# A change to a kernel

A Trainium2 kernel in raw Bass. Each change is traced through the code before it is run; then its result is given, and at the end why.

## The inputs

From the reference program:

~~~python
D_MODEL = 1024
BATCH = 1
SEQ = 512
DEPTH = 1
N_HEADS_A = 8
HEAD_DIM = 64
WIDTH_A = N_HEADS_A * HEAD_DIM
KV_RANK = 128
IDX_HEADS = 8
IDX_DIM = 64
TOPK_MAX = 256
N_HEADS_B = 8
WIDTH_B = N_HEADS_B * HEAD_DIM
BLOCK_Q = 128
N_BUCKETS = 32
MAX_EXACT = N_BUCKETS // 2
MAX_DISTANCE = 128
ATTN_SCALE = HEAD_DIM ** -0.5
IDX_SCALE = (IDX_HEADS ** -0.5) * (IDX_DIM ** -0.5)
N_GROUPS = 4
EXPERTS_PER_GROUP = 8
N_EXPERTS = N_GROUPS * EXPERTS_PER_GROUP
D_EXPERT = 256
TOP_K_INNER = 2
PLE_DIM = 256
EPS = 1e-6
_COLS = [
    ("q_a", WIDTH_A),
    ("c_kv", KV_RANK),
    ("q_idx", IDX_HEADS * IDX_DIM),
    ("k_idx", IDX_DIM),
    ("w_idx", IDX_HEADS),
    ("qkv_b", 3 * WIDTH_B),
    ("gate_a", D_MODEL),
    ("gate_b", D_MODEL),
]
IN_COLS = sum(c for _, c in _COLS)
DEPTH_2 = 2
N_META = 16
N_EVEN = (DEPTH_2 + 1) // 2
N_ODD = DEPTH_2 // 2
LRU_WIDTH = D_MODEL // 2
LRU_HEADS = 4
LRU_HEAD_DIM = LRU_WIDTH // LRU_HEADS
CONV_WIDTH = 4
LRU_C = 8.0
MLA_V = 64
def setup_inputs(seed=0):
    out = dict(first_inputs(seed))
    for name, value in second_inputs(seed + 1).items():
        if name != "x":
            out[name + "_2"] = value
    return out
def setup_inputs(seed=0):
    import zlib
    import numpy as np
    out = dict(_drawn_inputs(seed))
    spreads = {}
    factors = {'kv_norm': 2.809,
     'b_r1': 7.657,
     'b_r2': 6.272,
     'ple_norm': 5.872,
     'ev_conv_b_2': 27.248,
     'ev_b_rg_a_2': 200.0,
     'ev_b_rg_x_2': 200.0,
     'ev_q_norm_g_2': 8.0,
     'ev_kv_norm_g_2': 8.0,
     'ev_w_rg_a_2': 32.384,
     'ev_lru_lambda_2': 23.232,
     'ev_conv_w_2': 8.0,
     'ev_w_rg_x_2': 8.0}
    for name, (base, spread) in spreads.items():
        noise = np.random.default_rng([zlib.crc32(name.encode()), seed]).standard_normal(out[name].shape)
        drawn = base * np.exp(spread * noise) if base else spread * noise
        out[name] = jnp.asarray(drawn.astype(out[name].dtype))
    for name, factor in factors.items():
        out[name] = (out[name] * factor).astype(out[name].dtype)
    return out
~~~

## The kernel

This version passes the check below. Parts that the changes do not touch are left out, as marked.

~~~python
import math
from contextlib import ExitStack, contextmanager
import numpy as np
import concourse.bass as bass
from concourse import mybir
F32 = mybir.dt.float32
F32R = mybir.dt.float32r
ALU = mybir.AluOpType
ACT = mybir.ActivationFunctionType
AX = mybir.AxisListType.X
ds = bass.ds
P = 128
D = 1024
DT = D // P
SEQ = 512
META = 16
T2 = SEQ + META
HALF = T2 // 2
QT = SEQ // P
# ... lines 20 to 32 left out
RET_HEADS = 4
# ... lines 34 to 45 left out
PAIRED = TOP_K * SEQ
PAIR_T = PAIRED // P
WINDOWS = (PAIRED - EXPERTS) // P + EXPERTS
WIDE = PAIRED + P
TAB = WINDOWS + 1
# ... lines 51 to 64 left out
TOK2 = [(0, META)] + [(META + P * i, P) for i in range(QT)]
BIAS_W = SEQ + P
class Waits:
    def __init__(self, eng, sems):
        self.eng, self.sems = eng, sems
        self.base, self.local, self.per, self.i = {}, {}, {}, None
    def value(self, name, back=0):
        at = self.base.get(name, 0) + self.local.get(name, 0) - back
        return at if self.i is None or not self.per.get(name) else self.i * self.per[name] + at
# ... lines 74 to 79 stand in the diff
    def until(self, name, back=0):
        if self.base.get(name, 0) + self.local.get(name, 0) > back:
            self.eng.wait_ge(self.sems[name], self.value(name, back))
    @contextmanager
    def loop(self, times, **per):
        for n, k in self.local.items():
            self.base[n] = self.base.get(n, 0) + k
        self.local, self.per = {}, per
        with self.eng.Fori(0, times) as i:
            self.i = i
            yield i
        self.i = None
        assert {n: k for n, k in self.local.items() if k} == {n: k for n, k in per.items() if k}, (self.local, per)
        for n, k in per.items():
            self.base[n] = self.base.get(n, 0) + k * times
        self.local, self.per = {}, {}
class Stop(Exception):
    pass
def build(nc, a, stop=None, dump=None):
# ... lines 99 to 102 left out
    with ctx:
        def sb(name, shape):
            return ctx.enter_context(nc.sbuf_tensor(name, shape, F32))
        with nc.sbuf_tensor("area", [P, 34688], F32) as AREA:
# ... lines 107 to 109 left out
        HN = sb("normed", [P, DT, T2])
        RING = sb("weights", [P, SLOTS, D])
        V = sb("vectors", [P, N_VEC])
        CM = sb("matrices", [P, 5, P])
        R = sb("rstd", [P, T2])
        ps = ctx.enter_context(nc.psum_tensor("ps", [P, 8, 512], F32))
        IDENT, ONES, FLIP, NTRI, NONES = (CM[:, j] for j in range(5))
        def area(off, *shape):
            n = int(np.prod(shape))
            assert off + n <= 34688, (off, n)
            v = AREA[:, off:off + n]
            if len(shape) == 2:
                v = v.rearrange("p (a b) -> p a b", a=shape[0])
            if len(shape) == 3:
                v = v.rearrange("p (a b c) -> p a b c", a=shape[0], b=shape[1])
            return v
# ... lines 126 to 159 left out
        SLOT, COLUMN = area(1408, 2, QT), area(1416, 2)
        DIAGS = area(1424, 2, P)
# ... lines 162 to 164 left out
        HTOK, PICK = area(6144, QT, D), area(10240, QT, PAIRED)
# ... lines 166 to 171 left out
        IOTA = area(33664, PAIRED)
        PAIR_TMP = area(2048, PAIRED)
        WTAB = ctx.enter_context(nc.sbuf_tensor("windows", [P, 2 * TAB], mybir.dt.int32))[0:1]
        N2 = T2
        PG, PREC = area(0, 4, N2), area(2112, 4, N2 + 3)
        PQ, PKV, KPE, KPW = area(4236, 2, N2), area(5292, N2), area(5820, N2), area(6348, N2)
        XC, RA, RX = area(6876, 4, N2), area(8988, 4, N2), area(11100, 4, N2)
        QN, QP, QW, KN = area(13212, 4, N2), area(15324, 4, N2), area(17436, 4, N2), area(19548, 4, N2)
        V2 = area(21660, 5, 512)
        Y2 = area(24220, 8, N2)
        GELU = area(26332, 4, N2)
        LRU_T = area(2112, 4, N2)
        MASKW, ROPE_C, ROPE_S = area(28444, N2), area(28972, N2), area(29500, N2)
        LG2 = [area(30028, N2), area(30556, N2)]
        EX2 = [area(31084, N2), area(31612, N2)]
        PT2 = [area(32140, 5, P), area(32780, 5, P)]
        DG2 = [area(33420, P), area(33548, P)]
        SQN, SQP, SKN, SV2 = area(6876, N2), area(7404, N2), area(7932, N2), area(4236, 5, P)
# ... lines 190 to 192 left out
        FH, FL = part(0, 16, N2), part(8448, 16, N2)
        XH, XL = part(16896, DT, N2), part(21120, DT, N2)
        IN_MLP, IN_ODD = ([[part(off + D * j, D) for j in range(2)], [part(off + D * (2 + j), D) for j in range(2)]]
                          for off in (25344, 22912))
        XHO, XLO = part(4224, DT, N2), part(8448, DT, N2)
        RK, RV, RG = area(0, 8, N2), area(4224, 5, 2048), area(14464, 16, N2)
        SRK, SRV, RSC = area(22912, 2, N2), area(23968, 5, 512), area(26528, 1808)
        ROPED = area(27008, 2, N2)
        RSC_OFF = [0, 528, 1040, 1424, 1680]
        DECAY, COS, SIN = area(28336, 4, N2), area(30448, N2), area(30976, N2)
        ROT, RSQ = area(30448, 4, N2), area(32560, 4, N2)
        names = """x_in consts norm_sq norm_sum norm_sd norm_out ctr act_ops dve_ops pool_ops
            tile_done act_evac dve_evac chunk_begun rel_done rel_sb rel_used score_sum score_cut score_mask
            bias_vec bias_dram bias_rows bias_flip small_in logits smax expd diag tr pt o_done o_evac staged
            z_done soft sp sp_masked c_done a_raw a_masked merged flip_done
# ... lines 208 to 214 stand in the diff
        B1 = slice(META, T2)
        XA, HA = X[:, :, B1], HN[:, :, B1]
        def vec(name, j=0):
            return V[:, VEC_AT[name] + j:VEC_AT[name] + j + 1]
        def halves(bank):
            return ps[:, bank:bank + 2, 0:HALF]
# ... lines 221 to 224 left out
        def _(sp):
# ... lines 226 to 229 left out
            sp.dma_start(X[:, :, 0:META], a["meta"]).then_inc(S["meta_in"], 16)
# ... lines 231 to 253 left out
            w.wait("table")
# ... lines 255 to 282 left out
        def _(pe):
# ... lines 284 to 305 left out
            def take_parts(place):
                n = chunk["base"] + chunk["local"]
                chunk["local"] += 1
                w.wait("w_lo")
# ... lines 310 to 313 left out
            def begin_stage(evac, nb=4):
                w.until("act_evac")
                w.until("dve_evac")
                stage.update(n=0, evac=evac, nb=nb)
            def bank():
                n = stage["n"]
                stage["n"] += 1
                if n >= stage["nb"] or w.i is not None:
                    w.until(stage["evac"], stage["nb"] - 1)
                w.count(stage["evac"])
                return n % stage["nb"]
            def linear(rhs, wt, fresh=False):
                b = bank()
                for k in range(DT):
                    if fresh:
                        w.wait("norm_out")
                    ins = mm(ps[:, b], wt[:, k], rhs(k), start=k == 0, stop=k == DT - 1)
# ... lines 331 to 340 stand in the diff
                ins.then_inc(S["norm_sum"], 1)
            def body():
                pe.wait_ge(S["consts"], 32)
                norm_sum(8, SEQ, 7, lambda t: HN[:, t])
                hn = lambda k: HA[:, k]
                begin_stage("act_evac")
                for n in range(6):
                    linear(hn, take(), fresh=n == 0)
                w.wait("small_in", 16)
                w.count("dve_evac", 2)
                b = 2
                w.until("act_evac", 3)
# ... lines 353 to 357 left out
                w.wait("norm_sq")
                mm(ps[:, 7], ONES, R[:, 0:SEQ], start=True, stop=True).then_inc(S["norm_sum"], 1)
# ... lines 360 to 427 left out
                w.wait("merged", DT)
# ... lines 429 to 433 left out
                norm_sum(8, SEQ, 7, lambda t: HN[:, t])
# ... lines 435 to 451 left out
                for t in range(QT + 1):
                    o = ps[:, 6, EXPERTS * t:EXPERTS * t + EXPERTS]
                    for t2 in range(min(t + 1, QT)):
                        ins = mm(o, ONES, PICKED[:, t2], start=t2 == 0, stop=t == QT and t2 == QT - 1)
# ... lines 456 to 465 stand in the diff
                for k in range(DT):
                    for h in range(2):
                        b = bank()
                        for t in range(QT):
# ... lines 470 to 475 stand in the diff
                    for t in range(QT):
                        ins = mm(ps[:, b, P * t:P * t + P], WEIGH[:, t, P * n:P * n + P], IDENT,
                                 is_transpose=True, start=True, stop=True)
                    ins.then_inc(S["tile_done"], 1)
                w.until("act_evac")
# ... lines 481 to 497 left out
                norm_sum(8, SEQ, 7, lambda t: HN[:, t])
# ... lines 499 to 529 left out
                for n in range(8):
                    if n < 4:
                        w.wait("lru_x")
# ... lines 533 to 566 left out
                w.wait("lru_done", 4)
# ... lines 568 to 577 left out
                w.wait("x_lo", 8)
# ... lines 579 to 585 left out
                with pe_loop(2, 8, act_evac=8):
                    for _ in range(8):
                        wt, b = take(), 2 * bank()
                        for j, (c, width) in enumerate(TOK2):
                            o = ps[0:META, b + 1, 0:P] if j == 0 else ps[:, b, P * (j - 1):P * j]
# ... lines 591 to 599 left out
                with pe_loop(2, 8, dve_evac=4):
                    for _ in range(4):
                        linear2([take, take], lambda k: RG[:, k], DT)
# ... lines 603 to 608 left out
            def linear2(chunks, rhs, kts, fresh=None):
                b = 2 * bank()
                for m, wt in enumerate(chunks):
                    if callable(wt):
# ... lines 613 to 619 stand in the diff
                            if k == h == 0:
                                begun(ins)
                ins.then_inc(S["tile_done"], 1)
            def linear2_parts(chunks, high, low, place=IN_MLP):
                b = 2 * bank()
                for m in range(chunks):
                    wh, wl = take_parts(place)
                    for k in range(DT):
                        for h in range(2):
                            for j, (wt, x) in enumerate(((wh, high), (wl, high), (wh, low))):
                                ins = mm(ps[:, b + h, 0:HALF], wt[:, k], x[:, m * DT + k, HALF * h:HALF * h + HALF],
# ... lines 631 to 634 left out
            def layer_norm():
                begin_stage("dve_evac")
                for t in range(DT):
                    for h in range(2):
                        ins = mm(ps[:, 6 + h, 0:HALF], ONES, X[:, t, HALF * h:HALF * h + HALF], start=t == 0, stop=t == DT - 1)
                ins.then_inc(S["norm_sum"], 1)
                norm_sum(8, T2, 6, lambda t: X[:, t])
            def pe_mlp():
                w.wait("ln_out", 8)
                w.wait("x_lo", 8)
# ... lines 645 to 654 left out
            def pe_mla():
                units = [(h, t) for h in range(2) for t in range(5)]
                flat = ps[:, :, :].rearrange("p b c -> p (b c)")
                with w.loop(PAIRS, staged=4, smax=10, diag=10, pt=10, o_evac=1):
                    def logits(u):
# ... lines 660 to 673 left out
                        ins.then_inc(S["logits"], 1)
                    def transposed(u):
# ... lines 676 to 680 left out
                        for j, (kc, kw) in enumerate(TOK2[:t + 1]):
                            o = ps[0:META, 5, 0:width] if j == 0 else ps[:, 4, P * (j - 1):P * j]
                            ins = mm(o, EX2[u % 2][0:width, kc:kc + kw], DG2[u % 2][0:width, 0:width], start=True, stop=True)
                        ins.then_inc(S["tr"], 1)
                    def values(u):
# ... lines 686 to 689 left out
                        o = ps[r, 7, 0:META] if t == 0 else ps[r, 6, P * (t - 1):P * t]
# ... lines 691 to 694 left out
                    w.wait("staged", 4)
                    pe.nop(nofuse=True)
                    logits(0)
                    for u in range(10):
                        if u < 9:
                            logits(u + 1)
                        if u:
                            values(u - 1)
                        transposed(u)
                    w.wait("smax", 2)
                    values(9).then_inc(S["o_done"], 1)
# ... lines 706 to 713 stand in the diff
                        for lo, hi in ((0, min(T2 - c, 512)), (512, T2 - c)):
                            if hi <= lo:
                                continue
                            o = flat[0:kw, 1024 * (j % 2) + lo:1024 * (j % 2) + hi].rearrange("p (a c) -> p a c", a=1)
                            for k in range(2):
# ... lines 719 to 724 stand in the diff
                        for h in range(2):
                            for j, (c, kw) in enumerate(TOK2):
                                lo, hi = max(c, HALF * h), HALF * (h + 1)
                                if lo >= hi:
                                    continue
                                ins = mm(ps[:, 4 + 2 * (v % 2) + h, lo - HALF * h:HALF], SRV[0:kw, j, P * v:P * v + P],
# ... lines 731 to 739 stand in the diff
                    def logits(u):
                        h, t = units[u]
                        r = slice(HD * h, HD * h + HD)
                        if u >= 2:
                            w.wait("smax")
                        mm(ps[:, u % 2, 0:P * (t + 1)], ST1[r, P * t:P * t + P], ST2[r, 0:P * (t + 1)],
                           start=True, stop=True).then_inc(S["logits"], 1)
                    def gate(u):
                        if u % 2 == 0:
                            w.until("dve_evac", 1)
                            w.count("dve_evac")
# ... lines 751 to 772 left out
                    for _ in range(2):
                        w.wait("staged", 3)
# ... lines 775 to 785 left out
            def pe_stick():
                units = [(h, t) for h in range(2) for t in reversed(range(QT))]
                with w.loop(PAIRS, staged=3, sp_masked=8, a_masked=8, a_raw=8, o_evac=1):
# ... lines 789 to 810 left out
                    w.wait("staged", 3)
# ... lines 812 to 861 left out
        def _(act):
            w = Waits(act, S)
            fn = nc.scalar.activation
            def step(ins):
                ins.then_inc(S["act_ops"], 1)
                w.wait("act_ops")
            def squares(n, src, dst, fresh=False):
                nc.scalar.preload_act_table_set("natural_log_exp_and_others")
                for t in range(n):
                    if fresh:
                        w.wait("dve_evac")
                    fn(dst(t), src(t), ACT.Square).then_inc(S["norm_sq"], 1)
            def inverse_deviation(T, dim, eps):
                pv, rv = (ps[:, 7], R[:, 0:SEQ]) if T == SEQ else (halves(6), two(R[:, :]))
                w.wait("norm_sum")
                step(fn(rv, pv, ACT.Ln, scale=1.0 / dim, bias=vec(eps)))
                fn(rv, rv, ACT.Exp, scale=-0.5).then_inc(S["norm_sd"], 1)
# ... lines 879 to 883 left out
            def body():
# ... lines 885 to 900 left out
                fn(BVEC[:, BIAS_W // 2:], ps[0:HEADS, 5, 0:BIAS_W // 2], ACT.Copy).then_inc(S["bias_dram"], 1)
# ... lines 902 to 907 left out
                for h in range(HEADS):
                    w.wait("flip_done")
                    fn(BIAS[:, h], ps[:, 4 + h % 2], ACT.Copy).then_inc(S["bias_flip"], 1)
# ... lines 911 to 950 left out
                w.wait("table")
                w.wait("pad_in")
                def tokens(n, at):
# ... lines 954 to 956 left out
                    fn(XW[n % 2], XS[:, :, ds(first, P)], ACT.Copy).then_inc(S["tokens_in"], 1)
# ... lines 958 to 979 left out
                for n in range(8):
                    w.wait("tile_done")
                    fn(SG2[n % 2], ps[:, 4 + n % 4], ACT.Sigmoid).then_inc(S["sg"], 1)
                    if n >= 1:
                        w.wait("dve_evac")
                        fn(MERGED[:, n - 1], XA[:, n - 1], ACT.Square).then_inc(S["norm_sq"], 1)
                nc.scalar.preload_act_table_set("natural_log_exp_and_others")
                w.wait("dve_evac")
                fn(MERGED[:, 7], XA[:, 7], ACT.Square).then_inc(S["norm_sq"], 1)
# ... lines 989 to 1003 left out
                for j in range(4):
                    w.wait("lru_r")
                    fn(LRU_T[:, j], RA[:, j], ACT.Tanh)
                    fn(RA[:, j], RA[:, j], ACT.Exp, scale=-1.0).then_inc(S["lru_t"], 1)
# ... lines 1008 to 1017 left out
                w.count("tile_done", 8)
# ... lines 1019 to 1027 left out
                for n in range(8):
                    high(use + 8 + n, place=IN_ODD)
                    evac(two(RK[:, n]), halves(2 * (n % 4)), scale=1.0 / 16)
                with w.loop(2, tile_done=8) as i:
                    for n in range(8):
# ... lines 1033 to 1035 left out
                        fn(RG[:, ds(i * 8 + n, 1), :].rearrange("p a (h c) -> p (a h) c", h=2), halves(b), ACT.Silu).then_inc(S["act_evac"], 1)
                with w.loop(2, tile_done=8) as i:
                    for n in range(8):
                        w.wait("tile_done")
                        b = 2 * (n % 4)
# ... lines 1041 to 1047 stand in the diff
                        fn(two(ROT[:, v]), halves(b), ACT.Copy)
                        fn(two(RSQ[:, v]), halves(b), ACT.Square).then_inc(S["ret_used"], 1)
                    w.wait("norm_sum")
                    step(fn(two(R[:, :]), ps[:, 0:2, 0:HALF], ACT.Ln, scale=1.0 / 512, bias=vec("eps2")))
                    fn(R[:, :], R[:, :], ACT.Exp, scale=-0.5).then_inc(S["norm_sd"], 1)
                    w.wait("ret_y")
                at_stop("ret")
                w.count("tile_done", 8)
# ... lines 1056 to 1059 left out
            def copy_first(u, t):
                fn(PT[u % 2][:, 0:t + 1], ps[:, 2 + u % 2, 0:P * (t + 1)].rearrange("p (k c) -> p k c", k=t + 1),
                   ACT.Copy).then_inc(S["pt"], 1)
            def copy_second(u, t):
                width = TOK2[t][1]
                ins = fn(PT2[u % 2][0:META, 0, 0:width], ps[0:META, 5, 0:width], ACT.Copy)
                if t:
                    ins = fn(PT2[u % 2][:, 1:t + 1], ps[:, 4, 0:P * t].rearrange("p (k c) -> p k c", k=t), ACT.Copy)
                ins.then_inc(S["pt"], 1)
            def softmax_pairs(pairs, order, sizes, lg, ex, scale, copy):
                n = len(order)
                with w.loop(pairs, smax=n, tr=n, act_ops=n, o_done=1) as i:
# ... lines 1072 to 1085 left out
                    if copy is copy_first:
                        fn(QA[:, ds(i, 1), :], ps[:, 4:5], ACT.Copy).then_inc(S["o_evac"], 1)
                    else:
                        fn(Y2[:, ds(i + 4, 1), META:], ps[:, 6:7], ACT.Copy)
                        fn(Y2[:, ds(i + 4, 1), 0:META], ps[:, 7:8, 0:META], ACT.Copy).then_inc(S["o_evac"], 1)
            def act_stick():
                units = [(h, t) for h in range(2) for t in reversed(range(QT))]
                nc.scalar.preload_act_table_set("natural_log_exp_and_others")
                with w.loop(PAIRS, z_done=8, act_ops=16, sp=8, c_done=8, o_done=1) as i:
# ... lines 1095 to 1115 left out
                    fn(QB[:, ds(i, 1), :], ps[:, 6:7], ACT.Copy).then_inc(S["o_evac"], 1)
            def act_lru():
# ... lines 1118 to 1120 left out
                for j in range(4):
                    w.wait("lru_r")
                    fn(LRU_T[:, j], LRU_T[:, j], ACT.Sqrt).then_inc(S["lru_t"], 1)
            def layer_norm(kind, l):
                nc.scalar.preload_act_table_set("natural_log_exp_and_others")
                w.count("norm_sum")
                for t in range(DT):
                    w.wait("ln_cent")
                    fn(X[:, t], HN[:, t], ACT.Square).then_inc(S["norm_sq"], 1)
# ... lines 1130 to 1134 left out
                for t in range(DT):
                    w.wait("norm_out")
                    fn(X[:, t], HN[:, t], ACT.Identity, bias=vec(f"ln_{kind}_b", 8 * l + t)).then_inc(S["ln_out"], 1)
                    if kind == "mix" or l == 0:
                        fn((XH if kind == "mix" else XHO)[:, t], HN[:, t], ACT.Identity, bias=vec(f"ln_{kind}_b", 8 * l + t)).then_inc(S["x_hi"], 1)
            def high(n, i=None, place=IN_MLP):
# ... lines 1141 to 1143 left out
                fn(place[0][n % 2], RING[:, n % SLOTS], ACT.Copy).then_inc(S["w_hi"], 1)
# ... lines 1145 to 1169 left out
            except Stop:
                fn(LAM[:, 23:24], V[:, 0:1], ACT.Copy).then_inc(S["xq"], 1)
        @block.vector
        def _(dve):
            w = Waits(dve, S)
            v = nc.vector
            def step(ins, k=1):
                ins.then_inc(S["dve_ops"], 1)
                w.wait("dve_ops", k)
            def bc(x, *shape):
                return x.unsqueeze(2).to_broadcast([P, *shape])
            def rms(n, T, gain, src, dst):
                w.count("norm_sum")
                w.wait("norm_sd")
# ... lines 1184 to 1192 left out
            def layer_norm(kind, l):
                w.wait("norm_sum")
                step(v.tensor_scalar(two(R[:, :]), halves(6), 1.0 / D, None, ALU.mult))
                for t in range(DT):
                    v.tensor_tensor(HN[:, t], X[:, t], R[:, :], ALU.subtract).then_inc(S["ln_cent"], 1)
                w.count("norm_sum")
                w.wait("norm_sd")
# ... lines 1200 to 1202 left out
            def body():
# ... lines 1204 to 1271 left out
                for x, swapped in [(QP[:, j], QW[:, j]) for j in range(4)] + [(KPE, KPW)]:
                    v.tensor_tensor(x, x, ROPE_C, ALU.mult)
                    step(v.tensor_tensor(swapped, swapped, ROPE_S, ALU.mult))
                    step(v.tensor_tensor(x, x, swapped, ALU.add))
# ... lines 1276 to 1279 left out
                w.count("tile_done", 13 + 8 + 16 + 5)
# ... lines 1281 to 1289 left out
                for x in (HN, RK):
                    for h in range(RET_HEADS):
# ... lines 1292 to 1295 left out
                        v.tensor_tensor(x1, x1, COS, ALU.mult)
                        step(v.tensor_tensor(x2, x2, COS, ALU.mult))
                        v.tensor_tensor(x1, x1, t2, ALU.subtract)
# ... lines 1299 to 1323 stand in the diff
                    for n in range(4):
                        w.wait("tile_done")
                        accumulate(X[:, ds(i * 4 + n, 1), :].rearrange("p a (h c) -> p (a h) c", h=2), halves(2 * n), ALPHA)
# ... lines 1327 to 1329 left out
            def low_inputs(high, low):
                for t in range(DT):
                    w.wait("x_hi")
                    v.tensor_tensor(low[:, t], X[:, t], high[:, t], ALU.subtract).then_inc(S["x_lo"], 1)
            def mlp(l):
                low_inputs(XH, XL)
                for half in range(2):
                    with w.loop(2, act_evac=8, dve_ops=16) as i:
                        for n in range(8):
                            w.wait("act_evac")
                            f, at = HN[:, n:n + 1], ds(i * 8 + n, 1)
                            v.tensor_tensor(FH[:, at, :], f, f, ALU.mult).then_inc(S["dve_ops"], 1)
                            step(v.tensor_tensor(f, f, f, ALU.mult), 2)
                            v.tensor_tensor(FL[:, at, :], f, FH[:, at, :], ALU.subtract).then_inc(S["dve_evac"], 1)
                    w.count("tile_done", 16)
                    with w.loop(2, tile_done=4) as i:
# ... lines 1346 to 1350 left out
            def stage_first(i):
                for out, src in ((ST1, QA), (ST2, KA)):
                    v.tensor_copy(out.unsqueeze(1), src[:, ds(i, 1), :]).then_inc(S["staged"], 1)
                v.tensor_copy(KI.rearrange("p (t c) -> p t c", t=QT), VA[:, :, ds(i * P, P)]).then_inc(S["staged"], 1)
            def stage_second(i):
                for out, src in ((SQN, QN), (SQP, QP), (SKN, KN)):
                    v.tensor_copy(out.unsqueeze(1), src[:, ds(i, 1), :]).then_inc(S["staged"], 1)
                v.tensor_copy(SV2[0:META, 0], V2[0:META, 0, ds(i * P, P)])
                v.tensor_copy(SV2[:, 1:5], V2[:, 1:5, ds(i * P, P)]).then_inc(S["staged"], 1)
# ... lines 1360 to 1379 left out
            def recurrence(i, u):
# ... lines 1381 to 1383 left out
                w.wait("lru_t")
                step(v.scalar_tensor_tensor(out=state, in0=root, scalar=-2.0 ** -58, in1=state, op0=ALU.add, op1=ALU.mult))
                step(v.tensor_tensor_scan(out, keep, state, 0.0, ALU.mult, ALU.add))
                w.wait("gelu_done")
                v.tensor_tensor(out, out, gate, ALU.mult).then_inc(S["lru_done"], 1)
# ... lines 1389 to 1393 left out
            def softmax_pairs(pairs, order, stage, maximum, dg, rows_of, n_staged, steps, between=None):
                n = len(order)
                tiles = {gate_out: dict(tile_done=4), recurrence: dict(lru_t=1, gelu_done=1)}.get(between, {})
                with w.loop(pairs, logits=n, expd=n, dve_ops=steps, o_done=1, **tiles) as i:
                    stage(i)
                    def largest(u):
                        w.wait("logits")
# ... lines 1401 to 1416 left out
            def dve_stick():
                units = [(h, t) for h in range(2) for t in reversed(range(QT))]
                with w.loop(PAIRS, soft=8, o_done=1) as i:
                    for out, src in ((ST1, QB), (ST2, KB)):
                        v.tensor_copy(out.unsqueeze(1), src[:, ds(i, 1), :]).then_inc(S["staged"], 1)
                    v.tensor_copy(ST3.rearrange("p (t c) -> p t c", t=QT), VB[:, :, ds(i * P, P)]).then_inc(S["staged"], 1)
                    for u, (h, t) in enumerate(units):
                        width = SEQ - P * t
                        w.wait("soft")
                        v.scalar_tensor_tensor(out=SPP[h][:, SP_OFF[t]:SP_OFF[t] + width], in0=ps[:, u % 6, 0:width], scalar=0.0,
                                               in1=SPT[u % 2][:, 0:width], op0=ALU.max, op1=ALU.add).then_inc(S["sp"], 1)
# ... lines 1428 to 1438 left out
            def router():
# ... lines 1440 to 1463 left out
                step(v.tensor_tensor(eq8, es2, bc(m2, 4, 8), ALU.is_equal))
                first_of(eq8, oh2, run)
                for pick, inner in ((PICK1, oh1), (PICK2, oh2)):
                    for n in range(GROUPS):
                        step(v.tensor_tensor(pick[:, :, 8 * n:8 * n + 8], inner,
                                             oh[:, :, n].unsqueeze(2).to_broadcast([P, 4, 8]), ALU.mult))
                v.tensor_tensor(PICKED, PICK1, PICK2, ALU.add).then_inc(S["route_ev"], 1)
                w.wait("route_x", 2)
                step(v.tensor_reduce(pg, sh, AX, ALU.add))
                step(v.reciprocal(pg, pg))
                step(v.tensor_scalar(w1, diff, 1.0, None, ALU.add))
# ... lines 1475 to 1480 left out
                step(v.tensor_scalar(one, cnt, 0.0, 1.0, ALU.mult, ALU.add))
                step(v.tensor_tensor_scan(end, one, cnt, 0.0, ALU.mult, ALU.add))
                step(v.tensor_tensor(start, end, cnt, ALU.subtract))
                step(v.tensor_tensor(PICKED, ps[:, 6, 0:128].rearrange("p (t e) -> p t e", t=QT),
                                     start.unsqueeze(1).to_broadcast([P, QT, EXPERTS]), ALU.add))
# ... lines 1486 to 1491 stand in the diff
                step(v.tensor_tensor_scan(wend, one, many, 0.0, ALU.mult, ALU.add))
                step(v.tensor_tensor(wfirst, wend, many, ALU.subtract))
# ... lines 1494 to 1500 stand in the diff
                step(v.tensor_scalar(COLUMN[:, 0:1], COLUMN[:, 0:1], float(MOE_AT), None, ALU.add))
                step(v.tensor_scalar(off, wfirst, row, -float(P), ALU.subtract, ALU.mult))
                step(v.scalar_tensor_tensor(out=off, in0=start, scalar=-float(PAIRED), in1=off, op0=ALU.add, op1=ALU.add))
                step(v.tensor_tensor(off, off, t1, ALU.mult))
                step(v.tensor_reduce(COLUMN[:, 1:2], off, AX, ALU.add))
                step(v.tensor_scalar(COLUMN[:, 1:2], COLUMN[:, 1:2], float(PAIRED), None, ALU.add))
# ... lines 1507 to 1526 stand in the diff
                w.wait("table")
                def hidden(n):
                    w.wait("sg")
# ... lines 1530 to 1532 left out
                def down(n, at):
                    first = dve.value_load(WTAB[:, at], min_val=0, max_val=PAIRED)
                    if n:
                        w.wait("dn_evac", 2)
                    for h in range(2):
                        w.wait("dn_done")
                        v.tensor_copy(YS[:, 4 * h:4 * h + 4, ds(first, P)],
                                      ps[:, 4 + 2 * (n % 2) + h].rearrange("p (j c) -> p j c", j=4)).then_inc(S["dn_evac"], 1)
                hidden(0)
                for n in (1, 2):
                    hidden(n)
                    down(n - 1, slice(TAB + n - 1, TAB + n))
                with w.loop((WINDOWS - 3) // 4, sg=4, gu_done=8, dn_done=8, dn_evac=8) as i:
                    for n in range(3, 7):
                        hidden(n)
                        down(n - 1, ds(i * 4 + (TAB + n - 1), 1))
                down(WINDOWS - 1, slice(TAB + WINDOWS - 1, TAB + WINDOWS))
# ... lines 1550 to 1555 left out
            def dve_lru():
# ... lines 1557 to 1571 left out
                w.wait("pad_zero")
                w.wait("act_evac", 4)
                for j in range(4):
# ... lines 1575 to 1581 left out
                    ins.then_inc(S["lru_x"], 1)
# ... lines 1583 to 1585 left out
                for j in range(4):
                    w.wait("act_evac")
                    v.tensor_scalar(RA[:, j], RA[:, j], sp8[:, j:j + 1], None, ALU.mult).then_inc(S["lru_r"], 1)
                w.wait("act_evac", 4)
                for j in range(4):
                    w.wait("lru_t")
# ... lines 1592 to 1595 left out
                    v.tensor_scalar(LRU_T[:, j], LRU_T[:, j], 2.0 ** -116, None, ALU.max).then_inc(S["lru_r"], 1)
# ... lines 1597 to 1599 left out
            except Stop:
                nc.vector.memset(LAM[:, 22:23], 0.0).then_inc(S["xq"], 1)
        @block.gpsimd
        def _(pool):
            w = Waits(pool, S)
            g = nc.gpsimd
            def step(ins):
                ins.then_inc(S["pool_ops"], 1)
                w.wait("pool_ops")
# ... lines 1609 to 1612 left out
            def body():
# ... lines 1614 to 1630 left out
                w.wait("staged", 3)
# ... lines 1632 to 1653 left out
                for n in range(DT):
                    w.wait("dve_evac")
                    g.tensor_tensor(MERGED[:, n], GATES[:, n], GATES[:, DT + n], ALU.add).then_inc(S["merged"], 1)
                at_stop("x1")
                w.wait("merged", DT)
                g.memset(XS[:, :, PAIRED:], 0.0).then_inc(S["pad_in"], 1)
                pool.dma_start(IOTA, a["iota"]).then_inc(S["iota_in"], 16)
# ... lines 1661 to 1666 left out
                g.memset(PREC[:, :, 0:3], 0.0).then_inc(S["pad_zero"], 1)
# ... lines 1668 to 1674 left out
                for j in range(4):
                    w.wait("gelu_th")
                    step(g.tensor_scalar(GELU[:, j], GELU[:, j], 0.5, 0.5, ALU.mult, ALU.add))
                    g.tensor_tensor(PG[:, j], PG[:, j], GELU[:, j], ALU.mult).then_inc(S["gelu_done"], 1)
# ... lines 1679 to 1681 left out
                w.wait("norm_sum", 5 + 2 + 2 + 1)
# ... lines 1683 to 1691 left out
            def low_parts(first, chunks, place=IN_MLP):
                with w.loop(chunks // 8, w_hi=8):
                    for n in range(first, first + 8):
                        w.wait("w_hi")
                        g.tensor_tensor(place[1][n % 2], RING[:, n % SLOTS], place[0][n % 2], ALU.subtract).then_inc(S["w_lo"], 1)
# ... lines 1697 to 1700 left out
            if stop:
                pool.wait_ge(S["xq"], 2)
# ... lines 1703 to 1726 left out
    for at in (0, HD):
# ... lines 1728 to 1809 left out
~~~

## The check

Each version is built for the chip and then run in the instruction-level simulator with its race detector on. The run must end, and the outputs must be finite and agree with the reference within bounds. A version can fail by a data race, a semaphore race, a deadlock, NaN or inf, wrong values, a read of memory that it has not written, or a refusal by the build. The simulator fills memory that was never written with NaN and refuses most reads of bytes that still belong to an earlier tile.

## Change 1, to the kernel above

~~~diff
--- before.py
+++ after.py
@@ -74,6 +74,9 @@
     def count(self, name, k=1):
         assert self.i is None or name in self.per, name
         self.local[name] = self.local.get(name, 0) + k
+    def next(self, name, k=1):
+        self.count(name, k)
+        return self.value(name)
     def wait(self, name, k=1, unit=1):
         self.count(name, k)
         self.eng.wait_ge(self.sems[name], self.value(name) * unit)
@@ -208,7 +211,7 @@
             route_done route_ev route_e rank_done table_in table_rows table iota_in pad_in pick_in weigh_in
             tokens_in gate_on sg gu_done hid dn_done dn_evac
             p_in meta_in out_done ln_cent ln_out c2_in c3_in hot_in bvec_out wr_in route_x lam_exp gelu_in gelu_th
-            gelu_done xq w_hi w_lo x_hi x_lo lru_t pad_zero lru_x lru_r lru_done hidden ret_s ret_used ret_o ret_y""".split()
+            gelu_done xq w_hi w_lo x_hi x_lo lru_t pad_zero lru_x lru_r lru_done hidden ret_s ret_v ret_used ret_o ret_y""".split()
         S = {n: ctx.enter_context(nc.semaphore(n)) for n in names}
         chunk_full = [ctx.enter_context(nc.semaphore(f"chunk_full{s}")) for s in range(SLOTS)]
         bias_scratch = nc.dram_tensor("bias_scratch", (HEADS, BIAS_W), F32, kind="Internal")
@@ -331,10 +334,9 @@
                     if k == 0:
                         begun(ins)
                 ins.then_inc(S["tile_done"], 1)
-            def norm_sum(n, T, b, src, waited=False, at=META):
+            def norm_sum(n, T, b, src, at=META):
                 for t in range(n):
-                    if not waited:
-                        w.wait("norm_sq")
+                    w.wait("norm_sq")
                     parts = [(0, at, SEQ)] if T == SEQ else [(0, 0, HALF), (1, HALF, HALF)]
                     for h, c, width in parts:
                         ins = mm(ps[:, b + h, 0:width], ONES, src(t)[:, c:c + width], start=t == 0, stop=t == n - 1)
@@ -456,10 +458,6 @@
                     if t < QT:
                         ins = mm(o, NTRI, PICKED[:, t], start=False, stop=True)
                 ins.then_inc(S["rank_done"], 1)
-                w.wait("table_in")
-                for j in range(2):
-                    ins = mm(ps[:, 6, P * j:P * j + P], ONES, DIAGS[:, j], start=True, stop=True)
-                ins.then_inc(S["table_rows"], 1)
                 w.until("act_evac")
                 w.wait("pick_in", QT)
                 begin_stage("act_evac")
@@ -470,6 +468,10 @@
                             ins = mm(ps[:, b], HTOK[:, t, P * k:P * k + P], PICK[:, t, SEQ * h:SEQ * h + SEQ],
                                      start=t == 0, stop=t == QT - 1)
                         ins.then_inc(S["tile_done"], 1)
+                w.wait("table_in")
+                for j in range(2):
+                    ins = mm(ps[:, 6, P * j:P * j + P], ONES, DIAGS[:, j], start=True, stop=True)
+                ins.then_inc(S["table_rows"], 1)
                 w.wait("weigh_in", QT)
                 for n in range(PAIR_T):
                     b = bank()
@@ -613,7 +615,7 @@
                         wt = wt()
                     for k in range(kts):
                         if fresh:
-                            w.wait(fresh)
+                            pe.wait_ge(S[fresh], w.next(fresh))
                         for h in range(2):
                             ins = mm(ps[:, b + h, 0:HALF], wt[:, k], rhs(m * DT + k)[:, HALF * h:HALF * h + HALF],
                                      start=m == k == 0, stop=m == len(chunks) - 1 and k == kts - 1)
@@ -706,8 +708,9 @@
                     w.wait("o_evac")
             def pe_retention():
                 flat = ps[:, :, :].rearrange("p b c -> p (b c)")
-                with w.loop(RET_HEADS, staged=2, ret_s=5, ret_used=4, ret_y=1) as i:
-                    w.wait("staged", 2)
+                w.count("norm_sd", 5 + 2 + 2)
+                with w.loop(RET_HEADS, staged=1, ret_s=5, ret_v=1, ret_used=4, norm_sd=1) as i:
+                    w.wait("staged")
                     for j, (c, kw) in enumerate(TOK2):
                         if j >= 2:
                             w.wait("ret_s")
@@ -719,6 +722,7 @@
                                 ins = mm(o, SRK[:, k, c:c + kw], HN[:, ds(i * 2 + k, 1), c + lo:c + hi], start=k == 0, stop=k == 1)
                         ins.then_inc(S["logits"], 1)
                     w.wait("ret_s", 2)
+                    w.wait("ret_v")
                     for v in range(4):
                         if v >= 2:
                             w.wait("ret_used")
@@ -731,9 +735,14 @@
                                          RSC[0:kw, RSC_OFF[j] + lo - c:RSC_OFF[j] + hi - c],
                                          start=j == 0, stop=True, skip_group_check=True)
                         ins.then_inc(S["ret_o"], 1)
-                    w.wait("ret_used", 2)
-                    norm_sum(4, T2, 0, lambda t: RSQ[:, t], waited=True)
-                    w.wait("ret_y")
+                    for v in range(4):
+                        if v >= 2:
+                            w.wait("ret_used")
+                        for h in range(2):
+                            ins = mm(ps[:, h, 0:HALF], ONES, RSQ[:, v, HALF * h:HALF * h + HALF], start=v == 0, stop=v == 3)
+                    ins.then_inc(S["norm_sum"], 1)
+                    w.wait("norm_sd")
+                w.wait("ret_y", RET_HEADS)
             def pe_dsa():
                 units = [(h, t) for h in range(2) for t in range(QT)]
                 with pe_loop(PAIRS // 2, 8, staged=6, smax=16, diag=16, pt=16, o_evac=2, dve_evac=8):
@@ -1041,7 +1050,9 @@
                         fn(RV[:, 1:5, ds(i * 1024 + P * n, P)], ps[:, b].rearrange("p (t c) -> p t c", t=4), ACT.Copy)
                         fn(RV[0:META, 0, ds(i * 1024 + P * n, P)], ps[0:META, b + 1, 0:P], ACT.Copy).then_inc(S["act_evac"], 1)
                 nc.scalar.preload_act_table_set("natural_log_exp_and_others")
-                with w.loop(RET_HEADS, ret_o=4, norm_sum=1, act_ops=1, ret_y=1):
+                with w.loop(RET_HEADS, ret_o=4, norm_sum=1, act_ops=1, ret_y=1) as i:
+                    fn(SRV[:, 1:5], RV[:, 1:5, ds(i * 512, 512)], ACT.Copy)
+                    fn(SRV[0:META, 0], RV[0:META, 0, ds(i * 512, 512)], ACT.Copy).then_inc(S["ret_v"], 1)
                     for v in range(4):
                         w.wait("ret_o")
                         b = 4 + 2 * (v % 2)
@@ -1299,25 +1310,28 @@
                         step(v.tensor_tensor(x2, x2, t1, ALU.add))
                 w.wait("act_evac", 32)
                 flat = ps[:, :, :].rearrange("p b c -> p (b c)")
-                w.until("staged")
-                with w.loop(RET_HEADS, logits=5, norm_sum=1, norm_sd=1, dve_ops=4, ret_y=1) as i:
-                    v.tensor_copy(SRK, RK[:, ds(i * 2, 2), :]).then_inc(S["staged"], 1)
-                    v.tensor_copy(SRV[:, 1:5], RV[:, 1:5, ds(i * 512, 512)])
-                    v.tensor_copy(SRV[0:META, 0], RV[0:META, 0, ds(i * 512, 512)]).then_inc(S["staged"], 1)
+                v.tensor_copy(SRK, RK[:, 0:2]).then_inc(S["staged"], 1)
+                def head(i, last=False):
                     for j, (c, kw) in enumerate(TOK2):
                         w.wait("logits")
                         lo = 1024 * (j % 2)
                         v.tensor_tensor(RSC[0:kw, RSC_OFF[j]:RSC_OFF[j] + T2 - c].unsqueeze(1),
                                         flat[0:kw, lo:lo + T2 - c].unsqueeze(1),
                                         DECAY[0:kw, ds(i, 1), 0:T2 - c], ALU.mult).then_inc(S["ret_s"], 1)
+                    for n in range(4):
+                        w.wait("ret_used")
+                        ins = v.tensor_tensor(ROT[:, n:n + 1], ROT[:, n:n + 1], RG[:, ds(i * 4 + n, 1), :], ALU.mult)
+                    step(ins)
                     w.count("norm_sum")
                     w.wait("norm_sd")
+                    if not last:
+                        v.tensor_copy(SRK, RK[:, ds(i * 2 + 2, 2), :]).then_inc(S["staged"], 1)
                     for n in range(4):
-                        step(v.tensor_tensor(ROT[:, n], ROT[:, n], R[:, :], ALU.mult))
-                        g = RG[:, ds(i * 4 + n, 1), :]
-                        ins = v.tensor_tensor(g, g, ROT[:, n:n + 1], ALU.mult)
+                        ins = v.tensor_tensor(RG[:, ds(i * 4 + n, 1), :], ROT[:, n:n + 1], R[:, :].unsqueeze(1), ALU.mult)
                     ins.then_inc(S["ret_y"], 1)
-                    w.wait("ret_y")
+                with w.loop(RET_HEADS - 1, logits=5, norm_sum=1, norm_sd=1, ret_used=4, dve_ops=1) as i:
+                    head(i)
+                head(RET_HEADS - 1, last=True)
                 at_stop("ret")
                 w.count("tile_done", 48)
                 with w.loop(2, tile_done=4) as i:
@@ -1486,6 +1500,12 @@
                 for j, pick in enumerate((PICK1, PICK2)):
                     step(v.tensor_tensor(PRODUCT, PICKED, pick, ALU.mult))
                     step(v.tensor_reduce(SLOT[:, j], PRODUCT, AX, ALU.add))
+                w.wait("iota_in", 16)
+                w.wait("merged", DT)
+                for t in range(QT):
+                    step(v.tensor_scalar(PICK[:, t], IOTA, SLOT[:, 0, t:t + 1], None, ALU.is_equal))
+                    v.scalar_tensor_tensor(out=PICK[:, t], in0=IOTA, scalar=SLOT[:, 1, t:t + 1], in1=PICK[:, t],
+                                           op0=ALU.is_equal, op1=ALU.add).then_inc(S["pick_in"], 1)
                 step(v.tensor_scalar(many, cnt, 0.0, None, ALU.is_gt))
                 for j in range(1, QT):
                     step(v.scalar_tensor_tensor(out=many, in0=cnt, scalar=float(P * j), in1=many, op0=ALU.is_gt, op1=ALU.add))
@@ -1494,7 +1514,6 @@
                 row = vec("row")
                 step(v.tensor_scalar(t1, wfirst, row, None, ALU.is_gt))
                 step(v.scalar_tensor_tensor(out=t1, in0=wend, scalar=row, in1=t1, op0=ALU.is_gt, op1=ALU.subtract))
-                w.wait("iota_in", 16)
                 step(v.tensor_scalar(t2, IOTA[:, 0:EXPERTS], 6.0, None, ALU.mult))
                 step(v.tensor_tensor(t2, t2, t1, ALU.mult))
                 step(v.tensor_reduce(COLUMN[:, 0:1], t2, AX, ALU.add))
@@ -1507,20 +1526,14 @@
                 for j in range(2):
                     ins = v.tensor_scalar(DIAGS[:, j], IDENT, COLUMN[:, j:j + 1], None, ALU.mult)
                 ins.then_inc(S["table_in"], 1)
-                w.wait("merged", DT)
-                for t in range(QT):
-                    step(v.tensor_scalar(PICK[:, t], IOTA, SLOT[:, 0, t:t + 1], None, ALU.is_equal))
-                    v.scalar_tensor_tensor(out=PICK[:, t], in0=IOTA, scalar=SLOT[:, 1, t:t + 1], in1=PICK[:, t],
-                                           op0=ALU.is_equal, op1=ALU.add).then_inc(S["pick_in"], 1)
-                    if t == 0:
-                        w.wait("table_rows")
-                        v.tensor_copy(WTAB.rearrange("p (a n) -> p a n", a=2),
-                                      ps[0:1, 6, 0:2 * P].rearrange("p (a n) -> p a n", a=2)[:, :, 0:TAB]).then_inc(S["table"], 1)
                 for t in range(QT):
                     step(v.tensor_scalar(WEIGH[:, t], IOTA, SLOT[:, 0, t:t + 1], w1[:, t:t + 1], ALU.is_equal, ALU.mult))
                     step(v.tensor_scalar(PAIR_TMP, IOTA, SLOT[:, 1, t:t + 1], w2[:, t:t + 1], ALU.is_equal, ALU.mult))
                     v.tensor_tensor(WEIGH[:, t], WEIGH[:, t], PAIR_TMP, ALU.add).then_inc(S["weigh_in"], 1)
                 w.wait("weigh_in", QT)
+                w.wait("table_rows")
+                v.tensor_copy(WTAB.rearrange("p (a n) -> p a n", a=2),
+                              ps[0:1, 6, 0:2 * P].rearrange("p (a n) -> p a n", a=2)[:, :, 0:TAB]).then_inc(S["table"], 1)
             def dve_moe():
                 w.count("tile_done", 2 * QT + 2 * DT + PAIR_T)
                 w.wait("act_evac", 2 * QT + 2 * DT + PAIR_T)
~~~

### Trace

1. The hunks, in order.
- `Waits.next`: counts and returns the value.
- New semaphore `ret_v`.
- PE `norm_sum`: drops `waited`.
- PE router: the `table_in` matmuls into `ps[:, 6]` and `table_rows` move after the `HTOK`/`PICK` stage.
- `linear2`: `w.wait(fresh)` becomes `pe.wait_ge(S[fresh], w.next(fresh))`.
- `pe_retention`: `staged` 1 per trip, waits on `ret_v` and `norm_sd`, inlined norm matmuls into banks 0 and 1, `ret_y` waited after the loop.
- ACT retention loop: now writes `SRV` from `RV`, increments `ret_v`.
- DVE retention: `SRK` staged ahead, `ROT *= RG` behind `ret_used`, `RG = ROT * R`, last head peeled; `w.until("staged")` and the per-trip `w.wait("ret_y")` go.
- DVE router: `iota_in`, `merged` and the `PICK` loop move up; the `WTAB` copy moves to the end.

2. `pe.wait_ge(S[fresh], w.next(fresh))` performs what `w.wait(fresh)` performs with `unit=1`. The `linear2` wait keeps its value.

3. PE `ret_used` counts. The `w.loop` declares `ret_used=4`. The value loop waits at `v = 2, 3`, giving local 1 and 2. The old `w.wait("ret_used", 2)` raised this to 4 before any `RSQ` read. The new norm loop waits at `v = 2, 3`, giving local 3 and 4. The total is 4, so the loop's assert holds.

4. Is each `RSQ[:, v]` read behind its write? ACT writes it with `fn(two(RSQ[:, v]), halves(b), ACT.Square).then_inc(S["ret_used"], 1)`, so `RSQ[:, v]` of trip `i` is complete at `ret_used = 4i + v + 1`. Trip 0: `v=0` needs 1, and PE has waited for 2. `v=1` needs 2, and has 2. `v=2` waits for 3, and `v=3` waits for 4. Trip 1 uses 6, 6, 7, 8; trip 3 uses 14, 14, 15, 16. Every read is covered. The norm matmuls write banks 0 and 1 while ACT may still read banks 4 to 7, which are other banks. DVE's reads of banks 0 to 3 ended at `ret_s = 5i + 5`, waited earlier in the trip.

5. PE `norm_sd`: is `5 + 2 + 2 = 9` the count before retention? The unchanged pool line `w.wait("norm_sum", 5 + 2 + 2 + 1)` gives 10 `norm_sum` increments. Each `layer_norm` increments `norm_sum` twice and `norm_sd` once, so the two constants need not match. Visible on PE are four RMS sums in the first block (three `norm_sum(8, SEQ, 7, ...)` calls and the `mm(ps[:, 7], ONES, R[:, 0:SEQ]...)`). The order of layer norms, mix, MLP, then the odd layer, puts two before retention. Reading the pool constant as 5 RMS sums plus 2 + 2 for two layer norms plus 1 for the first retention head gives 9 `norm_sum` increments before retention.

6. That reading gives `norm_sd` as 5 + 1 + 1 = 7 before retention. The alternative reading is 5 in the first block, 2 for the query and key-value norms of the even layer, then 2 for one layer norm and 1 for the next mean. It gives `norm_sd` as 5 + 2 + 1 + 1 = 9. The inputs hold both `ev_q_norm_g_2` and `ev_kv_norm_g_2`, so the second block has two RMS norms, and the first block has at least four visible ones. Total RMS sums are then at least 6, which rules out the first reading's 5. Seven RMS norms and two layer norms give 9. The pool wait then marks the mean of the second layer norm. The lines that fix the count are left out; the printed ones agree with 9.

7. With base 9, trip `i` ends at `norm_sd >= 10 + i`. ACT raises it with the `Exp` that follows `step(fn(two(R[:, :]), ps[:, 0:2, 0:HALF], ACT.Ln, ...))`, so ACT's read of banks 0 and 1 is complete before the next logits overwrite them.

8. PE `staged`: per trip 1. DVE increments once before the loop and once in heads 0, 1, 2: four in all, matching trips 0 to 3. The `SRK` rewrite in head `i` follows `logits` waits up to `5i + 5`, so PE's reads of `SRK` are complete. The slices are `RK[:, 2:4]`, `[4:6]`, `[6:8]`, within 8. Can the first copy read stale `RK`? The last rope write `step(v.tensor_tensor(x2, x2, t1, ALU.add))` is waited. Old `w.until("staged")` waited only on what DVE itself had counted.

9. `SRK` is `area(22912, 1056)` and `SRV` is `area(23968, 2560)`, overlapping `IN_ODD` at 22912 to 27008. DVE's first copy follows `w.wait("act_evac", 32)`, as before.

10. ACT's new `SRV` write, trip 0. It overwrites `IN_ODD` bytes, taken here as used only in the `RK` stage; ACT waited on `tile_done` of later stages, so PE's reads ended. The other access is the read of `RV`. ACT itself wrote `RV` in the loop just before, ending with `fn(RV[0:META, 0, ...]).then_inc(S["act_evac"], 1)`. In the old code DVE read `RV` after `w.wait("act_evac", 32)`. Now ACT runs `preload_act_table_set`, enters the loop and reads `RV[:, 1:5, ds(i * 512, 512)]` with no wait on `act_evac` or `act_ops`.

11. Which bytes? Trip 0 reads columns 0 to 511, written in the first trip of the `RV` loop at `n = 0..3`. Did ACT ever wait on their completion? Its only waits there are `tile_done`. PE's `bank()` runs `w.until(stage["evac"], nb - 1)` inside loops, with `nb = 4`: the tile numbered `m` starts after the evacuation of `m - 4`. ACT waited `tile_done` for tile 15, so evacuations up to 11 are complete, covering columns 0 to 1535 transitively. The `act_evac` increment sits on the second copy of each pair, on ACT's in-order queue. Trip 3 reads columns 1536 to 2047, long after DVE's `act_evac` 32 wait, passed on through `ret_y`. The read is ordered.

12. `SRV` rewrite, trip `i + 1`: ACT waited `ret_o` up to `4i + 4`, so PE's reads are done. PE waits `ret_v = i + 1` before reading.

13. DVE head. `ROT[:, n] *= RG` waits `ret_used = 4i + n + 1`; `step` covers the write before the final multiply. `ROT`, `R` and `RSQ` are rewritten by ACT only after `w.wait("ret_y")`. `RSC` rewrite in head `i + 1` follows `norm_sd`, after PE's value matmuls. `ROT` overlaps `COS`/`SIN`, last read before staging. The removed `w.wait("ret_y")` guarded no DVE reread: `RG` slices differ per head. PE waits `ret_y = 4` before reading `RG`. The product `ROT * RG * R` is unchanged up to rounding. In the peeled head `ds(3, 1)` takes a constant, in bounds.

14. Router. `PICK` writes still follow `merged`. Bank 6: DVE's read of ranks and counts precedes `table_in`; the stage uses banks 0 to 3. The `WTAB` copy now reads bank 6 late; expert matmuls start only after ACT's `w.wait("table")` and `tokens_in`. PE order `pick_in`, `table_in`, `weigh_in` matches DVE order, and of these `table_rows` needs only `pick_in` and `table_in`, so no cycle forms.

15. No printed line shows a fault. The riskiest new access is ACT's read of `RV`, closed by `bank()`'s wait on `act_evac`; the `norm_sd` base of 9 agrees with what is printed. The forecast is a pass.

Verdict before the run: it passes the check (chance of passing: 66 in 100).

### Result

The version passed the check.

## Why change 1 passed

A near version read memory that it had not written, or went out of bounds:

~~~text
RuntimeError: Attempt to read data for sbuf tensor area (id: 6) accessed memory that's potentially conflicting with
  - parts (line 111, 
~~~

From that version to this one:

~~~diff
--- before.py
+++ after.py
@@ -202,5 +202,4 @@
         SRK, SRV, RSC = area(22912, 2, N2), area(23968, 5, 512), area(26528, 1808)
         ROPED = area(27008, 2, N2)
-        KEYS = area(0, 10, N2)
         RSC_OFF = [0, 528, 1040, 1424, 1680]
         DECAY, COS, SIN = area(28336, 4, N2), area(30448, N2), area(30976, N2)
@@ -1313,5 +1312,5 @@
                 flat = ps[:, :, :].rearrange("p b c -> p (b c)")
                 v.tensor_copy(SRK, RK[:, 0:2]).then_inc(S["staged"], 1)
-                with w.loop(RET_HEADS, logits=5, norm_sum=1, norm_sd=1, ret_used=4, dve_ops=1) as i:
+                def head(i, last=False):
                     for j, (c, kw) in enumerate(TOK2):
                         w.wait("logits")
@@ -1326,8 +1325,12 @@
                     w.count("norm_sum")
                     w.wait("norm_sd")
-                    v.tensor_copy(SRK, KEYS[:, ds(i * 2 + 2, 2), :]).then_inc(S["staged"], 1)
+                    if not last:
+                        v.tensor_copy(SRK, RK[:, ds(i * 2 + 2, 2), :]).then_inc(S["staged"], 1)
                     for n in range(4):
                         ins = v.tensor_tensor(RG[:, ds(i * 4 + n, 1), :], ROT[:, n:n + 1], R[:, :].unsqueeze(1), ALU.mult)
                     ins.then_inc(S["ret_y"], 1)
+                with w.loop(RET_HEADS - 1, logits=5, norm_sum=1, norm_sd=1, ret_used=4, dve_ops=1) as i:
+                    head(i)
+                head(RET_HEADS - 1, last=True)
                 at_stop("ret")
                 w.count("tile_done", 48)
~~~

The change stages the next head's keys early, so the riskiest index is the prefetch on the last head. `RK` is `area(0, 8, N2)`: eight rows, elements 0 to 4223. `ds(i * 2 + 2, 2)` reads rows 2 to 3, 4 to 5 and 6 to 7 for heads 0, 1 and 2. For head 3 it would read rows 8 and 9. `if not last:` and the peeled `head(RET_HEADS - 1, last=True)` skip that copy.

The near version ran all four heads in one loop and widened the view to `KEYS = area(0, 10, N2)`. Its last trip read elements 4224 to 5279. These lie at the start of `RV`, in the slab written only on `RV[0:META, 0, ...]`. On partitions 16 to 127 those bytes were not rewritten after `XHO`, likely, since `RV` starts at the offset of `XHO` and the `part` views cover them; the message names `area` against `parts` but no view. The rule is the check's: most reads of bytes that still belong to an earlier tile are refused. The unit of `part` offsets is left out.

The extra copy fed no matmul, so harm on a chip is not shown. Other new orderings hold through `ret_used`, `ret_v` and `norm_sd`, among other waits.

The trace in hindsight. Step 8 decided it: four `staged` increments and slices `RK[:, 2:4]` to `[6:8]`, within eight rows. Step 8 is also right where it says "The last rope write `step(v.tensor_tensor(x2, x2, t1, ALU.add))` is waited" as covering stale `RK`: the `x1` subtract before it carries no step of its own but is covered by queue order before that waited increment. Steps 5 and 6 rested on left-out lines for the `norm_sd` base of 9; the pass agrees with it. Step 9's overlap with `IN_ODD` assumed `part` and `area` share units, which is left out. Step 10's "used only in the `RK` stage" is too narrow: the `HN` and `RG` stages use `IN_ODD` too, all before the `RV` stage whose `tile_done` ACT waited on, so its conclusion stands. Step 11's `nb = 4` and step 14's start of the expert matmuls also rested on unprinted lines.

To carry over. When a loop is changed to prefetch the next trip's slice, compute the index on the last trip and check that it stays inside rows written under that name; widening the view over neighbouring bytes can read another tile's data.
